# A change to a kernel

A Trainium2 kernel in Tile for eight cores. Each change is traced through the code before it is run; then its result is given, and at the end why.

## The reference

~~~python
import math
import jax, jax.numpy as jnp
from jax import lax
import numpy as np
D_MODEL = 1024
BATCH = 1
SEQ = 2048
DEPTH = 2
HEAD_DIM = 64
N_HEADS_SB = 4
N_HEADS_DIL = 12
W_SB = N_HEADS_SB * HEAD_DIM
W_DIL = N_HEADS_DIL * HEAD_DIM
MIX_WIDTH = W_SB + W_DIL
IN_COLS = 4 * W_SB + 4 * W_DIL
DIL_PATTERNS = ((128, 1), (512, 4), (2048, 16))
ROPE_THETA = 500000.0
ROPE_DIM = HEAD_DIM // 4
BLOCK = 128
EPS = 1e-6
kernel_name = "hybrid_stickbreak_dilated_gated"
def _rmsnorm(x, g):
    xf = x.astype(jnp.float32)
    y = xf * lax.rsqrt(jnp.mean(xf * xf, axis=-1, keepdims=True) + EPS)
    return (y * g.astype(jnp.float32)).astype(x.dtype)
def _partial_rope(x, pos):
    half = ROPE_DIM // 2
    inv_freq = 1.0 / (ROPE_THETA ** (jnp.arange(half, dtype=jnp.float32) * 2.0 / ROPE_DIM))
    ang = pos.astype(jnp.float32)[:, None] * inv_freq[None, :]
    cos = jnp.cos(ang)[None, :, None, :]
    sin = jnp.sin(ang)[None, :, None, :]
    xf = x.astype(jnp.float32)
    x1 = xf[..., :half]
    x2 = xf[..., half:ROPE_DIM]
    rot = jnp.concatenate([x1 * cos - x2 * sin, x2 * cos + x1 * sin], axis=-1)
    return jnp.concatenate([rot, xf[..., ROPE_DIM:]], axis=-1).astype(x.dtype)
def _stick_breaking(q, k, v):
    B, S, H, Dh = q.shape
    nblk = S // BLOCK
    scale = 1.0 / math.sqrt(Dh)
    qt = q.transpose(0, 2, 1, 3)
    kt = k.transpose(0, 2, 1, 3)
    vt = v.transpose(0, 2, 1, 3)
    idx = jnp.arange(BLOCK)
    tri_in = (idx[:, None] > idx[None, :]).astype(jnp.float32)
    blk_idx = jnp.arange(nblk)
    tri_blk = (blk_idx[:, None] > blk_idx[None, :]).astype(jnp.float32)
    outs = []
    for i in range(nblk):
        nk = i + 1
        lk = nk * BLOCK
        qblk = qt[:, :, i * BLOCK:(i + 1) * BLOCK]
        z = jnp.einsum('bhqd,bhkd->bhqk', qblk, kt[:, :, :lk],
                       preferred_element_type=jnp.float32) * scale
        qpos = i * BLOCK + idx
        mask = jnp.arange(lk)[None, :] < qpos[:, None]
        ls_z = jax.nn.log_sigmoid(z)
        log_surv = jnp.where(mask, ls_z - z, 0.0)
        lsb = log_surv.reshape(B, H, BLOCK, nk, BLOCK)
        within = jnp.einsum('bhqnj,js->bhqns', lsb, tri_in,
                            precision=lax.Precision.HIGHEST)
        totals = jnp.sum(lsb, axis=-1)
        later = jnp.einsum('bhqm,mn->bhqn', totals, tri_blk[:nk, :nk],
                           precision=lax.Precision.HIGHEST)
        acc = (within + later[..., None]).reshape(B, H, BLOCK, lk)
        a = jnp.where(mask, jnp.exp(ls_z + acc), 0.0)
        o = jnp.einsum('bhqk,bhkd->bhqd', a, vt[:, :, :lk],
                       preferred_element_type=jnp.float32)
        outs.append(o.astype(q.dtype))
    o = jnp.concatenate(outs, axis=2)
    return o.transpose(0, 2, 1, 3)
def _dilated_window(q, k, v, window, dilation):
    B, S, H, Dh = q.shape
    r = dilation
    span = window // r
    L = S // r
    nb = -(-L // BLOCK)
    Lp = nb * BLOCK
    scale = 1.0 / math.sqrt(Dh)
    def to_blocks(t):
        t = t.reshape(B, L, r, H, Dh).transpose(0, 2, 1, 3, 4)
        t = jnp.pad(t, ((0, 0), (0, 0), (0, Lp - L), (0, 0), (0, 0)))
        return t.reshape(B, r, nb, BLOCK, H, Dh)
    def with_prev(t):
        prev = jnp.concatenate([jnp.zeros_like(t[:, :, :1]), t[:, :, :-1]], axis=2)
        return jnp.concatenate([prev, t], axis=3)
    qb = to_blocks(q)
    kk = with_prev(to_blocks(k))
    vv = with_prev(to_blocks(v))
    i = jnp.arange(BLOCK)[:, None]
    j = jnp.arange(2 * BLOCK)[None, :]
    n = jnp.arange(nb)[:, None, None]
    dist = BLOCK + i - j
    mask = (dist >= 0) & (dist <= span) & ((n > 0) | (j >= BLOCK))
    mask = mask[None, None, :, None]
    s = jnp.einsum('brnqhd,brnkhd->brnhqk', qb, kk,
                   preferred_element_type=jnp.float32) * scale
    s = jnp.where(mask, s, -jnp.inf)
    m = jnp.max(s, axis=-1, keepdims=True)
    p = jnp.exp(s - m)
    l = jnp.sum(p, axis=-1, keepdims=True)
    o = jnp.einsum('brnhqk,brnkhd->brnqhd', p, vv,
                   preferred_element_type=jnp.float32)
    o = o / jnp.transpose(l, (0, 1, 2, 4, 3, 5))
    log_den = (m + jnp.log(l))[..., 0].transpose(0, 1, 2, 4, 3)
    o = o.reshape(B, r, Lp, H, Dh)[:, :, :L].transpose(0, 2, 1, 3, 4).reshape(B, S, H, Dh)
    log_den = log_den.reshape(B, r, Lp, H)[:, :, :L].transpose(0, 2, 1, 3).reshape(B, S, H)
    return o, log_den
def _dilated_mixture(q, k, v):
    outs, dens = [], []
    for window, dilation in DIL_PATTERNS:
        o, ld = _dilated_window(q, k, v, window, dilation)
        outs.append(o)
        dens.append(ld)
    outs = jnp.stack(outs, axis=0)
    alpha = jax.nn.softmax(jnp.stack(dens, axis=0), axis=0)
    return jnp.sum(alpha[..., None] * outs, axis=0).astype(q.dtype)
def setup_float32(seed: int = 0) -> dict:
    key = jax.random.key(0)
    ks = jax.random.split(key, 6)
    x = jax.random.normal(ks[0], (BATCH, SEQ, D_MODEL), jnp.float32)
    norm_g = 1.0 + 0.02 * jax.random.normal(ks[1], (DEPTH, D_MODEL), jnp.float32)
    w_in = jax.random.normal(ks[2], (DEPTH, D_MODEL, IN_COLS), jnp.float32) * D_MODEL ** -0.5
    q_norm_g = 1.0 + 0.02 * jax.random.normal(ks[3], (DEPTH, HEAD_DIM), jnp.float32)
    k_norm_g = 1.0 + 0.02 * jax.random.normal(ks[4], (DEPTH, HEAD_DIM), jnp.float32)
    w_out = jax.random.normal(ks[5], (DEPTH, MIX_WIDTH, D_MODEL), jnp.float32) * (
        MIX_WIDTH ** -0.5 * (2 * DEPTH) ** -0.5)
    return {"x": x, "norm_g": norm_g, "w_in": w_in, "q_norm_g": q_norm_g,
            "k_norm_g": k_norm_g, "w_out": w_out}
def reference_float32(x, norm_g, w_in, q_norm_g, k_norm_g, w_out):
    B, S, _ = x.shape
    pos = jnp.arange(S)
    cuts = np.cumsum([W_SB] * 4 + [W_DIL] * 3).tolist()
    for layer in range(DEPTH):
        h = _rmsnorm(x, norm_g[layer])
        proj = jnp.einsum('bsd,dc->bsc', h, w_in[layer])
        qa, ka, va, ga, qd, kd, vd, gd = jnp.split(proj, cuts, axis=-1)
        heads = lambda t, n: t.reshape(B, S, n, HEAD_DIM)
        oa = _stick_breaking(heads(qa, N_HEADS_SB), heads(ka, N_HEADS_SB), heads(va, N_HEADS_SB))
        oa = oa.reshape(B, S, W_SB) * jax.nn.silu(ga)
        qd = _partial_rope(_rmsnorm(heads(qd, N_HEADS_DIL), q_norm_g[layer]), pos)
        kd = _partial_rope(_rmsnorm(heads(kd, N_HEADS_DIL), k_norm_g[layer]), pos)
        od = _dilated_mixture(qd, kd, heads(vd, N_HEADS_DIL))
        od = od.reshape(B, S, W_DIL) * jax.nn.silu(gd)
        y = jnp.einsum('bsc,cd->bsd', jnp.concatenate([oa, od], axis=-1), w_out[layer])
        x = x + y.astype(x.dtype)
    return x
_drawn_inputs = setup_float32
def setup_float32(seed=0):
    import zlib
    import numpy as np
    out = dict(_drawn_inputs(seed))
    spreads = {}
    factors = {'norm_g': 8.0, 'q_norm_g': 8.0, 'k_norm_g': 8.0}
    for name, (base, spread) in spreads.items():
        noise = np.random.default_rng([zlib.crc32(name.encode()), seed]).standard_normal(out[name].shape)
        drawn = base * np.exp(spread * noise) if base else spread * noise
        out[name] = __import__('jax').numpy.asarray(drawn.astype(out[name].dtype))
    for name, factor in factors.items():
        out[name] = (out[name] * factor).astype(out[name].dtype)
    return out
def setup_inputs():
    return {k: jnp.asarray(v).astype(jnp.bfloat16) for k, v in setup_float32(0).items()}
def reference(**inputs):
    out = reference_float32(**{k: v.astype(jnp.float32) for k, v in inputs.items()})
    return jax.tree.map(lambda v: v.astype(jnp.bfloat16), out)
~~~

## The kernel

This version passes the check below. Parts that the changes do not touch are left out, as marked.

~~~python
import numpy as np
import ml_dtypes
import concourse.bass as bass
from concourse import mybir
from concourse.kernels.custom_comms.mesh import tile_mesh_allgather_device, tile_mesh_alltoall_device
ALL = ("core_a", "core_b", "hbm")
GROUPS = [list(range(8))]
NEG = -1.0e30
EPS = 1e-6
ZMAX = 40.0
def input_shard_spec():
    return {"x": (None, ALL, None)}
def _constants():
    f32 = np.float32
    bf = ml_dtypes.bfloat16
    i = np.arange(128)
    add = lambda ok: np.where(ok, 0.0, NEG)
    def band(q, k):
        d = q[:, None] - k[None, :]
        return (d >= 0) & (d <= 128)
    mask = add(band(128 + i, np.arange(256))).astype(f32)
    t2 = add(band(np.arange(256), i)).T
    t1 = t2[:, :128]
    maskt = np.concatenate([t2, t2, t1, t1, t1, t1], 1).astype(bf)
    mb, mbt, msb = [], [], []
    for par in range(2):
        q = 512 + 2 * i + par
        ks = [384 + i, 512 + i, 640 + i]
        mb.append(add(band(q, np.concatenate(ks))))
        mbt.append(np.concatenate([add(band(q, ks[1])).T, add(band(q, ks[2])).T, add(band(q + 256, ks[2])).T], 1))
        strict = lambda kk: add(q[:, None] > kk[None, :]).T
        msb.append(np.concatenate([strict(ks[1]), strict(ks[2])], 1))
    mb = np.stack(mb).astype(f32)
    mbt = np.stack(mbt).astype(bf)
    msb = np.stack(msb).astype(bf)
    inv = (1.0 / (np.float32(500000.0) ** (np.arange(8, dtype=f32) * np.float32(2.0) / np.float32(16)))).astype(f32)
    ang = np.arange(2048, dtype=f32)[:, None] * inv[None, :]
    C = np.ones((64, 2048), f32)
    S = np.zeros((64, 2048), f32)
# ... lines 40 to 56 left out
    def regroup(n):
        p = np.zeros((128, 128), f32)
        p[i, (i % n) * (128 // n) + i // n] = 1.0
        return p
# ... lines 61 to 66 left out
def kernel(tc, ins, outs):
    nc = tc.nc
    dt = mybir.dt
    f32, fr, f16, b16 = dt.float32, dt.float32r, dt.float16, dt.bfloat16
    AF = mybir.ActivationFunctionType
    OP = mybir.AluOpType
    V, SC, G, PE, SY = nc.vector, nc.scalar, nc.gpsimd, nc.tensor, nc.sync
# ... lines 74 to 82 left out
    with st:
        cp = st.enter_context(tc.sbuf_pool(name="cp", bufs=1))
# ... lines 85 to 87 left out
        po = st.enter_context(tc.psum_pool(name="po", bufs=2))
        dr = st.enter_context(tc.tile_pool(name="dr", bufs=2, space=bass.MemoryType.DRAM))
        def ps_mm(name="mm"):
            return pm.tile([128, 512], f32, name="mm")
        turn = [0]
        def ps_p():
            turn[0] += 1
            return ps_mm() if turn[0] % 2 else po.tile([128, 512], f32, name="o")
        def ps_z():
            return pz.tile([128, 512], f32, name="sz")
        xt = cp.tile([128, 2, 1024], f32, name="xt")
        KA = cp.tile([128, 2048], fr, name="KA")
        KB = cp.tile([128, 2048], fr, name="KB")
        QA = cp.tile([128, 2048], fr, name="QA")
        QB = cp.tile([128, 1024], fr, name="QB")
        KBo = cp.tile([128, 1024], fr, name="KBo")
        KS = cp.tile([128, 2048], fr, name="KS")
        QS = cp.tile([128, 1024], fr, name="QS")
        vrecv = cp.tile([128, 8, 2, 192], f16, name="vrecv")
        grecv = cp.tile([128, 8, 256], f16, name="grecv")
        wp = st.enter_context(tc.sbuf_pool(name="wp", bufs=4))
        rope = cp.tile([128, 2, 256], f32, name="rope")
        mats = cp.tile([128, 640], fr, name="mats")
        mask = cp.tile([128, 256], f32, name="mask")
        maskt = cp.tile([128, 1024], b16, name="maskt")
        mb = cp.tile([128, 384], f32, name="mb")
        mbt = cp.tile([128, 384], b16, name="mbt")
        msb = cp.tile([128, 256], b16, name="msb")
        eyeb = cp.tile([128, 128], b16, name="eyeb")
        eyeh = cp.tile([128, 128], f16, name="eyeh")
        perms = cp.tile([128, 512], f32, name="perms")
        delta = cp.tile([128, 16], f32, name="delta")
        eps = cp.tile([128, 1], f32, name="eps")
        zero = cp.tile([128, 512], f16, name="zero")
        gcol = cp.tile([128, 4], f32, name="gcol")
        gq = cp.tile([128, 4], b16, name="gq")
        gb = cp.tile([128, 2, 1024], b16, name="gb")
        last = {}
        def warm(n, operand):
            p = ps_z()
            for _ in range(n):
                last["pe"] = PE.matmul(p[:], lhsT=operand[:, 0:128], rhs=operand[:, 0:512], start=True, stop=True).ins
        perm, bones, tri, ones, eyer = [mats[:, 128 * k:128 * k + 128] for k in range(5)]
        V.memset(eps[:], EPS)
        CHUNKS = [1792, 3328, 2048, 3584, 2304, 256, 1024, 3840, 1280, 768, 1536, 0, 512, 2560, 2816, 3072]
        W = {}
        def wslice(l, j):
            return w_in[l].rearrange("(k p) c -> p k c", p=128)[:, :, CHUNKS[j]:CHUNKS[j] + 256]
        def prefetch_w(l, j):
            W[l, j] = wp.tile([128, 8, 256], fr, name="wb")
            G.dma_start(out=W[l, j][:], in_=wslice(l, j))
        def load_w(l, j, stage):
            if j >= 16:
                return
            W[l, j] = t = wp.tile([128, 8, 256], fr, name="wb")
# ... lines 143 to 147 left out
        def norm_rows(l, i, src, gb, hT, np_):
            junk = np_.tile([128, 512], fr, name="sq", bufs=1)[:].bitcast(f16)
            h = np_.tile([128, 1024], fr, name="h", bufs=2)
            ss = np_.tile([128, 2], f32, name="ss", bufs=2)
# ... lines 152 to 159 left out
            for half in range(2):
# ... lines 161 to 164 left out
                (SC.copy if half else V.tensor_copy)(hT[:, half * 4:half * 4 + 4, i:256:2],
                                                     p[:].rearrange("p (k f) -> p k f", k=4))
        def v1(t, b, nb=1):
            return t[:, b * 128:(b + nb) * 128]
        def v2(t, res, n, nb=1):
            return t[:, n * 512 + res:(n + nb) * 512:4]
        def v2o(t, e, n, nb=1):
            return t[:, n * 256 + e:(n + nb) * 256:2]
        def v3(t, p):
            return t[:, p::t.shape[1] // 128]
        vslot = v1
        for l in range(2):
            with tc.sbuf_pool(name=f"p1_{l}", bufs=1) as p1, contextlib.ExitStack() as st_l:
                hT = p1.tile([128, 8, 256], fr, name="hT")
                def stage():
                    return p1.tile([128, 8, 256], b16, name="stg", bufs=4)
# ... lines 181 to 218 left out
                def k8(t):
                    return t[0:64].rearrange("p (r f) -> p r f", r=8)
# ... lines 221 to 223 left out
                def a2a(n, src):
                    inc = cc.remote_dma_broadcast_einops(dsts[n], src, remote_sem=cc.sems[n], rearrange="R p S f -> S p R f")
                    cc.wait_inc(cc.sems[n], inc, acquire=[dsts[n]])
                def sbuf_k():
                    return p1.tile([64, 8, 256], fr, name="sk", bufs=3)
# ... lines 229 to 242 left out
                def bc(t):
                    return t.unsqueeze(1).to_broadcast([128, 2, 256])
                def two(t):
                    return t[:].rearrange("p (b f) -> p b f", b=2)
                def qk_norm(p, gc):
                    sq = p1.tile([128, 512], fr, name="sq", bufs=1)
                    qg = p1.tile([128, 512], fr, name="qg", bufs=1)
                    SC.activation(sq[:], p[:], AF.Square)
                    SC.activation(qg[:], p[:], AF.Identity, scale=gc)
                    t1 = p1.tile([128, 512], f32, name="t1", bufs=2)
                    t2 = p1.tile([128, 512], f32, name="t2")
# ... lines 254 to 257 left out
                    rr = p1.tile([128, 512], f32, name="rr", bufs=2)
# ... lines 259 to 264 left out
                def heads(j):
                    return [(4 * (j % 3) + 2 * b + o // 64, o, b) for b in range(2) for o in (0, 64)]
                def parity(t):
                    return t.rearrange("p (c i) -> p i c", i=2)
                gQ, gK = gcol[:, 2 * l:2 * l + 1], gcol[:, 2 * l + 1:2 * l + 2]
                sKA, sKB = sbuf_k(), sbuf_k()
                sG = p1.tile([128, 8, 256], f16, name="sG")
# ... lines 272 to 294 left out
                def g_chunk(j, c):
                    p = proj(j)
                    eg = p1.tile([128, 512], f32, name="t1", bufs=2)
# ... lines 298 to 329 left out
                sQB = p1.tile([64, 8, 128], fr, name="sq2", bufs=2)
# ... lines 331 to 342 left out
                sQS = p1.tile([64, 8, 128], fr, name="sq2", bufs=2)
# ... lines 344 to 349 left out
                sV = p1.tile([128, 8, 2, 192], f16, name="sV")
# ... lines 351 to 366 left out
            with tc.sbuf_pool(name=f"p2_{l}", bufs=1) as p2:
                va = p2.tile([128, 3, 16, 128], f16, name="va")
                vb1 = p2.tile([128, 16, 128], f16, name="vb1")
                vb23 = p2.tile([128, 2, 8, 128], f16, name="vb23")
                vs = p2.tile([128, 16, 128], f16, name="vs")
                wo = p2.tile([128, 8, 1024], b16, name="wo")
                osend = p2.tile([128, 8, 256], f16, name="osend")
                recv = p2.tile([128, 8, 256], f16, name="recv")
# ... lines 375 to 378 left out
                vd = dr.tile([2048, 128], f16, name="vd")
# ... lines 380 to 393 left out
                mA = p2.tile([128, 48], f32, name="mA")
                mB = p2.tile([128, 48], f32, name="mB")
                G.memset(mB[:], 0.0)
                def rowmax(p, off, width, mk, dst):
                    junk = p2.tile([128, 384], b16, name="jk", bufs=2)
                    V.tensor_tensor_reduce(out=junk[:, 0:width], in0=p[:, off:off + width], in1=mk, scale=1.0, scalar=-3.0e38,
                                           op0=OP.add, op1=OP.max, accum_out=dst)
                def combine(m, Q, g):
                    p = ps_mm()
                    pj = perms[:, 0:128] if g == 16 else perms[:, 384:512]
                    PE.matmul(p[0:16, 0:128], lhsT=m[:, 0:16], rhs=pj, start=True, stop=True)
                    PE.matmul(p[0:16, 128:256], lhsT=m[:, 16:32], rhs=perms[:, 128:256], start=True, stop=True)
                    PE.matmul(p[0:16, 256:384], lhsT=m[:, 32:48], rhs=perms[:, 256:384], start=True, stop=True)
                    mt = p2.tile([16, 384], f32, name="mt", bufs=2)
                    V.tensor_copy(mt[:], p[0:16, 0:384])
                    d = dr.tile([16, 384], f32, name="md")
                    SY.dma_start(out=d[:], in_=mt[:])
                    Y = p2.tile([128, 3, 128], f32, name="Y", bufs=2)
                    hi = slice(64, 64 + g)
                    SY.dma_start(out=Y[hi, 0].rearrange("p (b j) -> p b j", b=g), in_=d[0:g, 0:128].rearrange("b (q j) -> q b j", q=g))
                    e = g // 4
                    for a in range(4):
                        SY.dma_start(out=Y[64 + a * e:64 + a * e + e, 1].rearrange("p (n j) -> p n j", n=4),
                                     in_=d[0:4 * e, 128 + 32 * a:160 + 32 * a].rearrange("(e n) j -> e n j", n=4))
                    last["sync"] = SY.dma_start(out=Y[hi, 2], in_=d[0:g, 256:384]).ins
                    V.tensor_tensor(out=Y[hi, 0], in0=Y[hi, 0], in1=Y[hi, 1], op=OP.max)
                    V.tensor_tensor(out=Y[hi, 0], in0=Y[hi, 0], in1=Y[hi, 2], op=OP.max)
                    V.tensor_tensor(out=Q[hi].rearrange("p (j q) -> p j q", q=g),
                                    in0=Y[hi, 0].unsqueeze(2).to_broadcast([g, 128, g]),
                                    in1=delta[hi, 0:g].unsqueeze(1).to_broadcast([g, 128, g]), op=OP.mult)
                def pass1():
                  for p3 in range(0, 16, 4):
                    yield
# ... lines 427 to 487 left out
                def stick():
                    for half in range(2):
                        os_ = pos.tile([128, 512], f32, name="os")
                        A = None
                        mlast = 8 * half + 7
                        for m in range(mlast, -1, -1):
                            yield
                            t0 = max(m // 2, 4 * half)
                            c0 = (t0 - 4 * half) * 128
                            L = 512 - c0
                            qs = slice(t0 * 128, 4 * half * 128 + 512)
                            diag = m // 2 >= 4 * half
                            p = ps_z()
                            PE.matmul(p[:, c0:512], lhsT=v1(KS, m), rhs=QS[:, qs], start=True, stop=not diag, skip_group_check=True)
                            if diag:
                                PE.matmul(p[:, c0:c0 + 128], lhsT=eyeb[:], rhs=msb[:, (m % 2) * 128:(m % 2) * 128 + 128], start=False, stop=True, skip_group_check=True)
                            zc = p2.tile([128, 512], fr, name="zc", bufs=2)
                            V.tensor_scalar(out=zc[:, c0:512], in0=p[:, c0:512], scalar1=ZMAX, scalar2=None, op0=OP.min)
                            e = p2.tile([128, 512], f32, name="e", bufs=2)
                            SC.activation(e[:, c0:512], zc[:, c0:512].bitcast(f32), AF.Exp)
                            sp = p2.tile([128, 512], fr, name="sp", bufs=2)
                            SC.activation(sp[:, c0:512], e[:, c0:512], AF.Ln, bias=1.0)
                            pw = ps_z()
                            PE.matmul(pw[:, c0:512], lhsT=eyer, rhs=zc[:, c0:512], start=True, stop=False, skip_group_check=True)
                            PE.matmul(pw[:, c0:512], lhsT=tri, rhs=sp[:, c0:512], start=False, stop=A is None, skip_group_check=True)
                            if A is not None:
                                ca = A[1]
                                PE.matmul(pw[:, ca:512], lhsT=ones, rhs=A[0][:, ca:512], start=False, stop=True, skip_group_check=True)
                            P = p2.tile([128, 512], f16, name="Ps", bufs=2)
                            SC.activation(P[:, c0:512], pw[:, c0:512], AF.Exp)
                            PE.matmul(os_[:, c0:512], lhsT=vs[:, m, :], rhs=P[:, c0:512], start=(m == mlast), stop=(m == 0), skip_group_check=True)
                            if m > 0:
                                An = p2.tile([128, 512], fr, name="A", bufs=2)
                                if A is None:
                                    G.memset(An[:].bitcast(f32), 0.0)
                                    G.tensor_copy(An[:, c0:512], sp[:, c0:512].bitcast(f32))
                                else:
                                    if A[1] > c0:
                                        G.tensor_copy(An[:, c0:A[1]], sp[:, c0:A[1]].bitcast(f32))
                                    last["pool"] = G.tensor_tensor(out=An[:, A[1]:512], in0=A[0][:, A[1]:512].bitcast(f32), in1=sp[:, A[1]:512].bitcast(f32), op=OP.add).ins
                                A = (An, c0)
                        s = slice(1024 + half * 512, 1024 + half * 512 + 512)
                        V.tensor_tensor(out=osend[64:128, 4 * half:4 * half + 4, 128:256], in0=os_[64:128].rearrange("p (t f) -> p t f", t=4),
                                        in1=grecv[64:128, 4 * half:4 * half + 4, 128:256], op=OP.mult)
                def interleave(a, b, ratio):
                    due = 0.0
                    for _ in a:
                        due += ratio
                        while due >= 1.0:
                            next(b, None)
                            due -= 1.0
                sb_gen = stick()
                interleave(pass1(), sb_gen, 0.35)
                combine(mB, QB, 8)
                for _ in range(3):
                    next(sb_gen, None)
                with tc.issue_after(last["sync"]):
                    for q in range(8):
# ... lines 546 to 553 left out
                def o_bank():
                    o = po.tile([128, 512], f32, name="o")
                    PE.matmul(o[:], lhsT=zero[:, 0:128], rhs=zero[:], start=True, stop=False, skip_group_check=True)
                    return o
                def acc(o, lhsT, rhs):
                    last["pv"] = PE.matmul(o, lhsT=lhsT, rhs=rhs, start=False, stop=False, skip_group_check=True).ins
                def finish(o, orow, lrow, gs, emit):
                    den = p2.tile([128, 512], f32, name="den", bufs=2)
                    rows = slice(orow, orow + 64)
                    SC.activation(den[rows], o[lrow:lrow + 64], AF.Ln)
                    SC.activation(den[rows], den[rows], AF.Exp, scale=-1.0)
                    V.tensor_tensor(out=den[rows].rearrange("p (t f) -> p t f", f=gs.shape[2]), in0=den[rows].rearrange("p (t f) -> p t f", f=gs.shape[2]), in1=gs, op=OP.mult)
                    emit(den[rows])
                def pass2():
                    PA3 = p2.tile([128, 16, 128], f16, name="PA3")
                    for p3 in range(0, 16, 4):
                        yield
                        p = ps_mm()
                        PE.matmul(p[:], lhsT=eyeb[:], rhs=maskt[:, 512:1024], start=True, stop=False, skip_group_check=True)
                        for k in range(4):
                            acc(p[:, k * 128:k * 128 + 128], v3(KA, p3 + k), v3(QA, p3 + k))
                        SC.activation(PA3[:, p3:p3 + 4], p[:].rearrange("p (b f) -> p b f", b=4), AF.Exp)
                    oa = o_bank()
                    for n in range(4):
                        oa_next = o_bank() if n < 3 else None
                        banks = {n: oa, n + 1: oa_next}
                        for q in range(16):
                            acc(oa[:, q::16], va[:, 2, q, :], PA3[:, q, n * 32:n * 32 + 32])
                        def o1(b):
                            return banks[b // 4][:, (b % 4) * 128:(b % 4) * 128 + 128]
                        for b in range(4 * n, 4 * n + 4, 2):
                            yield
                            p = ps_mm()
                            w = 384 if b == 14 else 512
                            PE.matmul(p[:, 0:w], lhsT=eyeb[:], rhs=maskt[:, 0:w], start=True, stop=False, skip_group_check=True)
                            for k in range(2):
                                acc(p[:, k * 256:k * 256 + 128], v1(KA, b + k), v1(QA, b + k))
                                if b + k < 15:
                                    acc(p[:, k * 256 + 128:k * 256 + 256], v1(KA, b + k), v1(QA, b + k + 1))
                            P = p2.tile([128, 512], f16, name="P", bufs=4)
                            SC.activation(P[:, 0:w], p[:, 0:w], AF.Exp)
                            for k in range(2):
# ... lines 596 to 599 left out
                        def o2(res, m):
                            return banks[m][:, res::4]
                        if n < 3:
                            for rp in range(0, 4, 2):
                                yield
                                p = ps_mm()
                                PE.matmul(p[:], lhsT=eyeb[:], rhs=maskt[:, 0:512], start=True, stop=False, skip_group_check=True)
                                for k in range(2):
                                    acc(p[:, k * 256:k * 256 + 256], v2(KA, rp + k, n), v2(QA, rp + k, n, 2))
                                P = p2.tile([128, 512], f16, name="P", bufs=4)
                                SC.activation(P[:], p[:], AF.Exp)
                                for k in range(2):
                                    for d in range(2):
                                        acc(o2(rp + k, n + d), va[:, 1, (rp + k) * 4 + n, :],
                                            P[:, k * 256 + d * 128:k * 256 + d * 128 + 128])
                        else:
                            yield
                            p = ps_mm()
                            PE.matmul(p[:], lhsT=eyeb[:], rhs=maskt[:, 512:1024], start=True, stop=False, skip_group_check=True)
                            for k in range(4):
                                acc(p[:, k * 128:k * 128 + 128], v2(KA, k, 3), v2(QA, k, 3))
                            P = p2.tile([128, 512], f16, name="P", bufs=4)
                            SC.activation(P[:], p[:], AF.Exp)
                            for k in range(4):
                                acc(o2(k, 3), va[:, 1, k * 4 + 3, :], P[:, k * 128:k * 128 + 128])
                        s = slice(n * 512, n * 512 + 512)
                        def emitA(gr, o=oa, n=n):
                            V.tensor_tensor(out=osend[0:64, 2 * n:2 * n + 2].rearrange("p h f -> p (h f)"), in0=o[0:64], in1=gr, op=OP.mult)
                        finish(oa, 0, 64, grecv[0:64, 2 * n:2 * n + 2, :], emitA)
                        oa = oa_next
                    PB3 = p2.tile([128, 8, 128], f16, name="PB3")
                    for p3 in range(0, 8, 4):
                        yield
                        p = ps_mm()
                        PE.matmul(p[:], lhsT=eyeb[:], rhs=maskt[:, 512:1024], start=True, stop=False, skip_group_check=True)
                        for k in range(4):
                            acc(p[:, k * 128:k * 128 + 128], v3(KBo, p3 + k), v3(QB, p3 + k))
                        SC.activation(PB3[:, p3:p3 + 4], p[:].rearrange("p (b f) -> p b f", b=4), AF.Exp)
                    ob = [o_bank(), o_bank()]
                    def ob1(t):
                        return ob[t // 4][:, (t % 4) * 128:(t % 4) * 128 + 128]
                    def ob2(e, n):
                        return ob[n // 2][:, (n % 2) * 256 + e:(n % 2) * 256 + 256:2]
                    for q in range(8):
                        for m in range(2):
                            acc(ob[m][:, q::8], vb23[:, 1, q, :], PB3[:, q, m * 64:m * 64 + 64])
                    for t in range(8):
                        yield
                        p = ps_mm()
                        w = 256 if t == 7 else 384
                        PE.matmul(p[:, 0:w], lhsT=eyeb[:], rhs=mbt[:, 0:w], start=True, stop=False, skip_group_check=True)
                        acc(p[:, 0:128], v1(KB, 2 * t), vslot(QB, t))
                        acc(p[:, 128:256], v1(KB, 2 * t + 1), vslot(QB, t))
                        if t < 7:
                            acc(p[:, 256:384], v1(KB, 2 * t + 1), vslot(QB, t + 1))
                        P = p2.tile([128, 512], f16, name="P", bufs=4)
                        SC.activation(P[:, 0:w], p[:, 0:w], AF.Exp)
                        pv = lambda c: P[:, c * 128:c * 128 + 128]
                        acc(ob1(t), vb1[:, 2 * t, :], pv(0))
                        acc(ob1(t), vb1[:, 2 * t + 1, :], pv(1))
                        if t < 7:
                            acc(ob1(t + 1), vb1[:, 2 * t + 1, :], pv(2))
                    for n in range(3):
                        yield
                        p = ps_mm()
                        PE.matmul(p[:], lhsT=eyeb[:], rhs=maskt[:, 0:512], start=True, stop=False, skip_group_check=True)
                        for e in range(2):
                            acc(p[:, e * 256:e * 256 + 256], v2o(KBo, e, n), v2o(QB, e, n, 2))
                        P = p2.tile([128, 512], f16, name="P", bufs=4)
                        SC.activation(P[:], p[:], AF.Exp)
                        for e in range(2):
                            for d in range(2):
                                acc(ob2(e, n + d), vb23[:, 0, e * 4 + n, :], P[:, e * 256 + d * 128:e * 256 + d * 128 + 128])
                    yield
                    p = ps_mm()
                    PE.matmul(p[:, 0:256], lhsT=eyeb[:], rhs=maskt[:, 512:768], start=True, stop=False, skip_group_check=True)
                    for e in range(2):
                        acc(p[:, e * 128:e * 128 + 128], v2o(KBo, e, 3), v2o(QB, e, 3))
                    P = p2.tile([128, 512], f16, name="P", bufs=4)
                    SC.activation(P[:, 0:256], p[:, 0:256], AF.Exp)
                    for e in range(2):
                        acc(ob2(e, 3), vb23[:, 0, e * 4 + 3, :], P[:, e * 128:e * 128 + 128])
                    for m in range(2):
                        def emitB(gr, o=ob[m], m=m):
                            V.tensor_tensor(out=osend[64:128, 4 * m:4 * m + 4, 0:128], in0=o[64:128].rearrange("p (t f) -> p t f", t=4),
                                            in1=gr.rearrange("p (t f) -> p t f", t=4), op=OP.mult)
                        s = slice(m * 512, m * 512 + 512)
                        finish(ob[m], 64, 0, grecv[64:128, 4 * m:4 * m + 4, 0:128], emitB)
                interleave(pass2(), sb_gen, 0.34)
                for _ in sb_gen:
                    pass
                with tc.issue_after(last["pv"]):
                    warm(22, zero)
                tile_mesh_alltoall_device(tc, recv[:], osend[:], replica_groups=GROUPS)
                for i in range(2):
                    for c in range(2):
                        cs = slice(c * 512, c * 512 + 512)
                        pa, pb = ps_mm(), ps_mm()
                        for k in range(8):
                            PE.matmul(pa[:], lhsT=recv[0:64, k, i:256:2], rhs=wo[0:64, k, cs], start=(k == 0), stop=(k == 7))
                            pr, kind = k % 4, k // 4
                            last["op"] = PE.matmul(pb[:], lhsT=recv[64:128, 2 * pr + i, kind * 128:kind * 128 + 128], rhs=wo[64:128, k, cs], start=(k == 0), stop=(k == 7)).ins
                        V.tensor_tensor(out=xt[:, i, cs], in0=xt[:, i, cs], in1=pa[:], op=OP.add)
                        V.tensor_tensor(out=xt[:, i, cs], in0=xt[:, i, cs], in1=pb[:], op=OP.add)
            if l == 0:
                with tc.issue_after(last["op"]):
                    warm(16, zero)
        with tc.sbuf_pool(name="fin", bufs=1) as fp:
            for i in range(2):
                xo = fp.tile([128, 1024], b16, name="xo", bufs=2)
                V.tensor_copy(xo[:], xt[:, i, :])
                full = fp.tile([128, 8, 1024], b16, name="full", bufs=2)
                tile_mesh_allgather_device(tc, full[:], xo[:], "R p f -> S p R f", replica_groups=GROUPS)
                for R in range(8):
                    rows = out[0, R * 256:R * 256 + 256, :].rearrange("(p i) d -> i p d", i=2)
                    (SY if R % 2 else SC).dma_start(out=rows[i], in_=full[:, R, :])
~~~

## The check

Each version is built for the chip and then run in the instruction-level simulator with its race detector on. The run must end, and the outputs must be finite and agree with the reference within bounds. A version can fail by a data race, a semaphore race, a deadlock, NaN or inf, wrong values, a read of memory that it has not written, or a refusal by the build. The simulator fills memory that was never written with NaN and refuses most reads of bytes that still belong to an earlier tile. Tile gives a tile its slot at its first write; tiles of one tag take their slots in the order in which the code first writes them, while other ready work may be reordered; a deadlock over slots is found when the kernel is built.

## Change 1, to the kernel above

~~~diff
--- before.py
+++ after.py
@@ -21,7 +21,8 @@
     mask = add(band(128 + i, np.arange(256))).astype(f32)
     t2 = add(band(np.arange(256), i)).T
     t1 = t2[:, :128]
-    maskt = np.concatenate([t2, t2, t1, t1, t1, t1], 1).astype(bf)
+    cap = lambda m: np.where(m == 0.0, 10.0, NEG).astype(bf)
+    maskt = cap(np.concatenate([t2, t2, t1, t1, t1, t1], 1))
     mb, mbt, msb = [], [], []
     for par in range(2):
         q = 512 + 2 * i + par
@@ -31,7 +32,7 @@
         strict = lambda kk: add(q[:, None] > kk[None, :]).T
         msb.append(np.concatenate([strict(ks[1]), strict(ks[2])], 1))
     mb = np.stack(mb).astype(f32)
-    mbt = np.stack(mbt).astype(bf)
+    mbt = cap(np.stack(mbt))
     msb = np.stack(msb).astype(bf)
     inv = (1.0 / (np.float32(500000.0) ** (np.arange(8, dtype=f32) * np.float32(2.0) / np.float32(16)))).astype(f32)
     ang = np.arange(2048, dtype=f32)[:, None] * inv[None, :]
@@ -173,6 +174,7 @@
         def v3(t, p):
             return t[:, p::t.shape[1] // 128]
         vslot = v1
+        ccs = contextlib.ExitStack()
         for l in range(2):
             with tc.sbuf_pool(name=f"p1_{l}", bufs=1) as p1, contextlib.ExitStack() as st_l:
                 hT = p1.tile([128, 8, 256], fr, name="hT")
@@ -537,7 +539,7 @@
                             next(b, None)
                             due -= 1.0
                 sb_gen = stick()
-                interleave(pass1(), sb_gen, 0.35)
+                interleave(pass1(), sb_gen, 0.55)
                 combine(mB, QB, 8)
                 for _ in range(3):
                     next(sb_gen, None)
@@ -551,46 +553,52 @@
                     with tc.issue_after(last["pool"]):
                         for j in range(4):
                             prefetch_w(1, j)
-                def o_bank():
+                def acc(o, lhsT, rhs, start=False):
+                    last["pv"] = PE.matmul(o, lhsT=lhsT, rhs=rhs, start=start, stop=False, skip_group_check=True).ins
+                def score(p, lhsT, rhs):
+                    PE.matmul(p, lhsT=lhsT, rhs=rhs, start=True, stop=True, skip_group_check=True)
+                def cap(P, m):
+                    V.tensor_tensor(out=P, in0=P, in1=m, op=OP.min)
+                def oa_bank(n):
                     o = po.tile([128, 512], f32, name="o")
-                    PE.matmul(o[:], lhsT=zero[:, 0:128], rhs=zero[:], start=True, stop=False, skip_group_check=True)
+                    for q in range(16):
+                        acc(o[:, q::16], va[:, 2, q, :], PA3[0][:, q, n * 32:n * 32 + 32], start=(q == 0))
                     return o
-                def acc(o, lhsT, rhs):
-                    last["pv"] = PE.matmul(o, lhsT=lhsT, rhs=rhs, start=False, stop=False, skip_group_check=True).ins
+                PA3 = [None]
                 def finish(o, orow, lrow, gs, emit):
                     den = p2.tile([128, 512], f32, name="den", bufs=2)
                     rows = slice(orow, orow + 64)
                     SC.activation(den[rows], o[lrow:lrow + 64], AF.Ln)
                     SC.activation(den[rows], den[rows], AF.Exp, scale=-1.0)
-                    V.tensor_tensor(out=den[rows].rearrange("p (t f) -> p t f", f=gs.shape[2]), in0=den[rows].rearrange("p (t f) -> p t f", f=gs.shape[2]), in1=gs, op=OP.mult)
-                    emit(den[rows])
+                    og = p2.tile([128, 512], f32, name="og", bufs=2)
+                    f = gs.shape[2]
+                    V.tensor_tensor(out=og[rows].rearrange("p (t f) -> p t f", f=f), in0=o[rows].rearrange("p (t f) -> p t f", f=f), in1=gs, op=OP.mult)
+                    emit(og[rows], den[rows])
                 def pass2():
-                    PA3 = p2.tile([128, 16, 128], f16, name="PA3")
+                    PA3[0] = p2.tile([128, 16, 128], f16, name="PA3")
                     for p3 in range(0, 16, 4):
                         yield
                         p = ps_mm()
-                        PE.matmul(p[:], lhsT=eyeb[:], rhs=maskt[:, 512:1024], start=True, stop=False, skip_group_check=True)
                         for k in range(4):
-                            acc(p[:, k * 128:k * 128 + 128], v3(KA, p3 + k), v3(QA, p3 + k))
-                        SC.activation(PA3[:, p3:p3 + 4], p[:].rearrange("p (b f) -> p b f", b=4), AF.Exp)
-                    oa = o_bank()
+                            score(p[:, k * 128:k * 128 + 128], v3(KA, p3 + k), v3(QA, p3 + k))
+                        pa3 = PA3[0][:, p3:p3 + 4].rearrange("p b f -> p (b f)")
+                        cap(p[:], maskt[:, 512:1024])
+                        SC.activation(pa3, p[:], AF.Exp)
+                    oa = oa_bank(0)
                     for n in range(4):
-                        oa_next = o_bank() if n < 3 else None
+                        oa_next = oa_bank(n + 1) if n < 3 else None
                         banks = {n: oa, n + 1: oa_next}
-                        for q in range(16):
-                            acc(oa[:, q::16], va[:, 2, q, :], PA3[:, q, n * 32:n * 32 + 32])
                         def o1(b):
                             return banks[b // 4][:, (b % 4) * 128:(b % 4) * 128 + 128]
                         for b in range(4 * n, 4 * n + 4, 2):
                             yield
                             p = ps_mm()
                             w = 384 if b == 14 else 512
-                            PE.matmul(p[:, 0:w], lhsT=eyeb[:], rhs=maskt[:, 0:w], start=True, stop=False, skip_group_check=True)
                             for k in range(2):
-                                acc(p[:, k * 256:k * 256 + 128], v1(KA, b + k), v1(QA, b + k))
-                                if b + k < 15:
-                                    acc(p[:, k * 256 + 128:k * 256 + 256], v1(KA, b + k), v1(QA, b + k + 1))
+                                wk = 256 if b + k < 15 else 128
+                                score(p[:, k * 256:k * 256 + wk], v1(KA, b + k), QA[:, (b + k) * 128:(b + k) * 128 + wk])
                             P = p2.tile([128, 512], f16, name="P", bufs=4)
+                            cap(p[:, 0:w], maskt[:, 0:w])
                             SC.activation(P[:, 0:w], p[:, 0:w], AF.Exp)
                             for k in range(2):
                                 for d in range(2):
@@ -603,10 +611,10 @@
                             for rp in range(0, 4, 2):
                                 yield
                                 p = ps_mm()
-                                PE.matmul(p[:], lhsT=eyeb[:], rhs=maskt[:, 0:512], start=True, stop=False, skip_group_check=True)
                                 for k in range(2):
-                                    acc(p[:, k * 256:k * 256 + 256], v2(KA, rp + k, n), v2(QA, rp + k, n, 2))
+                                    score(p[:, k * 256:k * 256 + 256], v2(KA, rp + k, n), v2(QA, rp + k, n, 2))
                                 P = p2.tile([128, 512], f16, name="P", bufs=4)
+                                cap(p[:], maskt[:, 0:512])
                                 SC.activation(P[:], p[:], AF.Exp)
                                 for k in range(2):
                                     for d in range(2):
@@ -615,101 +623,98 @@
                         else:
                             yield
                             p = ps_mm()
-                            PE.matmul(p[:], lhsT=eyeb[:], rhs=maskt[:, 512:1024], start=True, stop=False, skip_group_check=True)
                             for k in range(4):
-                                acc(p[:, k * 128:k * 128 + 128], v2(KA, k, 3), v2(QA, k, 3))
+                                score(p[:, k * 128:k * 128 + 128], v2(KA, k, 3), v2(QA, k, 3))
                             P = p2.tile([128, 512], f16, name="P", bufs=4)
+                            cap(p[:], maskt[:, 512:1024])
                             SC.activation(P[:], p[:], AF.Exp)
                             for k in range(4):
                                 acc(o2(k, 3), va[:, 1, k * 4 + 3, :], P[:, k * 128:k * 128 + 128])
                         s = slice(n * 512, n * 512 + 512)
-                        def emitA(gr, o=oa, n=n):
-                            V.tensor_tensor(out=osend[0:64, 2 * n:2 * n + 2].rearrange("p h f -> p (h f)"), in0=o[0:64], in1=gr, op=OP.mult)
+                        def emitA(og, rec, n=n):
+                            G.tensor_tensor(out=osend[0:64, 2 * n:2 * n + 2].rearrange("p h f -> p (h f)"), in0=og, in1=rec, op=OP.mult)
                         finish(oa, 0, 64, grecv[0:64, 2 * n:2 * n + 2, :], emitA)
                         oa = oa_next
                     PB3 = p2.tile([128, 8, 128], f16, name="PB3")
                     for p3 in range(0, 8, 4):
                         yield
                         p = ps_mm()
-                        PE.matmul(p[:], lhsT=eyeb[:], rhs=maskt[:, 512:1024], start=True, stop=False, skip_group_check=True)
                         for k in range(4):
-                            acc(p[:, k * 128:k * 128 + 128], v3(KBo, p3 + k), v3(QB, p3 + k))
-                        SC.activation(PB3[:, p3:p3 + 4], p[:].rearrange("p (b f) -> p b f", b=4), AF.Exp)
-                    ob = [o_bank(), o_bank()]
+                            score(p[:, k * 128:k * 128 + 128], v3(KBo, p3 + k), v3(QB, p3 + k))
+                        pb3 = PB3[:, p3:p3 + 4].rearrange("p b f -> p (b f)")
+                        cap(p[:], maskt[:, 512:1024])
+                        SC.activation(pb3, p[:], AF.Exp)
+                    ob = []
+                    for m in range(2):
+                        ob.append(po.tile([128, 512], f32, name="o"))
+                        for q in range(8):
+                            acc(ob[m][:, q::8], vb23[:, 1, q, :], PB3[:, q, m * 64:m * 64 + 64], start=(q == 0))
                     def ob1(t):
                         return ob[t // 4][:, (t % 4) * 128:(t % 4) * 128 + 128]
                     def ob2(e, n):
                         return ob[n // 2][:, (n % 2) * 256 + e:(n % 2) * 256 + 256:2]
-                    for q in range(8):
-                        for m in range(2):
-                            acc(ob[m][:, q::8], vb23[:, 1, q, :], PB3[:, q, m * 64:m * 64 + 64])
+                    def finishB(m):
+                        def emitB(og, rec):
+                            V.tensor_tensor(out=osend[64:128, 4 * m:4 * m + 4, 0:128], in0=og.rearrange("p (t f) -> p t f", t=4),
+                                            in1=rec.rearrange("p (t f) -> p t f", t=4), op=OP.mult)
+                        finish(ob[m], 64, 0, grecv[64:128, 4 * m:4 * m + 4, 0:128], emitB)
+                    for n in range(4):
+                        yield
+                        p = ps_mm()
+                        P = p2.tile([128, 512], f16, name="P", bufs=4)
+                        nd, w = (2, 512) if n < 3 else (1, 256)
+                        for e in range(2):
+                            score(p[:, e * nd * 128:(e + 1) * nd * 128], v2o(KBo, e, n), v2o(QB, e, n, nd))
+                        cap(p[:, 0:w], maskt[:, 0:512] if n < 3 else maskt[:, 512:768])
+                        SC.activation(P[:, 0:w], p[:, 0:w], AF.Exp)
+                        for e in range(2):
+                            for d in range(nd):
+                                c0 = (e * nd + d) * 128
+                                acc(ob2(e, n + d), vb23[:, 0, e * 4 + n, :], P[:, c0:c0 + 128])
                     for t in range(8):
                         yield
                         p = ps_mm()
                         w = 256 if t == 7 else 384
-                        PE.matmul(p[:, 0:w], lhsT=eyeb[:], rhs=mbt[:, 0:w], start=True, stop=False, skip_group_check=True)
-                        acc(p[:, 0:128], v1(KB, 2 * t), vslot(QB, t))
-                        acc(p[:, 128:256], v1(KB, 2 * t + 1), vslot(QB, t))
+                        score(p[:, 0:128], v1(KB, 2 * t), vslot(QB, t))
+                        score(p[:, 128:w], v1(KB, 2 * t + 1), QB[:, t * 128:t * 128 + w - 128])
+                        P = p2.tile([128, 512], f16, name="P", bufs=4)
+                        cap(p[:, 0:w], mbt[:, 0:w])
+                        SC.activation(P[:, 0:w], p[:, 0:w], AF.Exp)
+                        acc(ob1(t), vb1[:, 2 * t, :], P[:, 0:128])
+                        acc(ob1(t), vb1[:, 2 * t + 1, :], P[:, 128:256])
                         if t < 7:
-                            acc(p[:, 256:384], v1(KB, 2 * t + 1), vslot(QB, t + 1))
-                        P = p2.tile([128, 512], f16, name="P", bufs=4)
-                        SC.activation(P[:, 0:w], p[:, 0:w], AF.Exp)
-                        pv = lambda c: P[:, c * 128:c * 128 + 128]
-                        acc(ob1(t), vb1[:, 2 * t, :], pv(0))
-                        acc(ob1(t), vb1[:, 2 * t + 1, :], pv(1))
-                        if t < 7:
-                            acc(ob1(t + 1), vb1[:, 2 * t + 1, :], pv(2))
-                    for n in range(3):
-                        yield
-                        p = ps_mm()
-                        PE.matmul(p[:], lhsT=eyeb[:], rhs=maskt[:, 0:512], start=True, stop=False, skip_group_check=True)
-                        for e in range(2):
-                            acc(p[:, e * 256:e * 256 + 256], v2o(KBo, e, n), v2o(QB, e, n, 2))
-                        P = p2.tile([128, 512], f16, name="P", bufs=4)
-                        SC.activation(P[:], p[:], AF.Exp)
-                        for e in range(2):
-                            for d in range(2):
-                                acc(ob2(e, n + d), vb23[:, 0, e * 4 + n, :], P[:, e * 256 + d * 128:e * 256 + d * 128 + 128])
-                    yield
-                    p = ps_mm()
-                    PE.matmul(p[:, 0:256], lhsT=eyeb[:], rhs=maskt[:, 512:768], start=True, stop=False, skip_group_check=True)
-                    for e in range(2):
-                        acc(p[:, e * 128:e * 128 + 128], v2o(KBo, e, 3), v2o(QB, e, 3))
-                    P = p2.tile([128, 512], f16, name="P", bufs=4)
-                    SC.activation(P[:, 0:256], p[:, 0:256], AF.Exp)
-                    for e in range(2):
-                        acc(ob2(e, 3), vb23[:, 0, e * 4 + 3, :], P[:, e * 128:e * 128 + 128])
-                    for m in range(2):
-                        def emitB(gr, o=ob[m], m=m):
-                            V.tensor_tensor(out=osend[64:128, 4 * m:4 * m + 4, 0:128], in0=o[64:128].rearrange("p (t f) -> p t f", t=4),
-                                            in1=gr.rearrange("p (t f) -> p t f", t=4), op=OP.mult)
-                        s = slice(m * 512, m * 512 + 512)
-                        finish(ob[m], 64, 0, grecv[64:128, 4 * m:4 * m + 4, 0:128], emitB)
+                            acc(ob1(t + 1), vb1[:, 2 * t + 1, :], P[:, 256:384])
+                        if t == 3:
+                            finishB(0)
+                    finishB(1)
                 interleave(pass2(), sb_gen, 0.34)
                 for _ in sb_gen:
                     pass
                 with tc.issue_after(last["pv"]):
                     warm(22, zero)
                 tile_mesh_alltoall_device(tc, recv[:], osend[:], replica_groups=GROUPS)
+                if l == 1:
+                    full = [wp.tile([128, 8, 256], fr, name="wb")[:].bitcast(b16) for _ in range(4)]
+                    fin = ccs.enter_context(tc.collective(replica_groups=GROUPS, shared_outs=full, sems=4, stream="fin"))
                 for i in range(2):
                     for c in range(2):
                         cs = slice(c * 512, c * 512 + 512)
-                        pa, pb = ps_mm(), ps_mm()
+                        pa, pb = ps_p(), ps_p()
                         for k in range(8):
                             PE.matmul(pa[:], lhsT=recv[0:64, k, i:256:2], rhs=wo[0:64, k, cs], start=(k == 0), stop=(k == 7))
                             pr, kind = k % 4, k // 4
                             last["op"] = PE.matmul(pb[:], lhsT=recv[64:128, 2 * pr + i, kind * 128:kind * 128 + 128], rhs=wo[64:128, k, cs], start=(k == 0), stop=(k == 7)).ins
                         V.tensor_tensor(out=xt[:, i, cs], in0=xt[:, i, cs], in1=pa[:], op=OP.add)
-                        V.tensor_tensor(out=xt[:, i, cs], in0=xt[:, i, cs], in1=pb[:], op=OP.add)
+                        if l == 0:
+                            V.tensor_tensor(out=xt[:, i, cs], in0=xt[:, i, cs], in1=pb[:], op=OP.add)
+                        else:
+                            n = 2 * i + c
+                            xo = p2.tile([128, 512], b16, name="xo", bufs=4)
+                            V.tensor_tensor(out=xo[:], in0=xt[:, i, cs], in1=pb[:], op=OP.add)
+                            inc = fin.remote_dma_broadcast_einops(full[n], xo[:], remote_sem=fin.sems[n], repeat="R p f -> S p R f")
+                            fin.wait_inc(fin.sems[n], inc, acquire=[full[n]])
+                            (SC if c else SY).dma_start(out=out[0].rearrange("(r p i) d -> i p r d", r=8, i=2)[i, :, :, cs], in_=full[n])
+            ccs.close()
             if l == 0:
                 with tc.issue_after(last["op"]):
                     warm(16, zero)
-        with tc.sbuf_pool(name="fin", bufs=1) as fp:
-            for i in range(2):
-                xo = fp.tile([128, 1024], b16, name="xo", bufs=2)
-                V.tensor_copy(xo[:], xt[:, i, :])
-                full = fp.tile([128, 8, 1024], b16, name="full", bufs=2)
-                tile_mesh_allgather_device(tc, full[:], xo[:], "R p f -> S p R f", replica_groups=GROUPS)
-                for R in range(8):
-                    rows = out[0, R * 256:R * 256 + 256, :].rearrange("(p i) d -> i p d", i=2)
-                    (SY if R % 2 else SC).dma_start(out=rows[i], in_=full[:, R, :])
~~~

### Trace

1. Hunks in order.
   - `_constants`: `maskt` and `mbt` become 10/NEG tables through `cap`, same shapes and dtype.
   - `ccs` is a new ExitStack before the layer loop.
   - `interleave(pass1(), sb_gen, 0.55)` replaces 0.35.
   - `o_bank` goes. `acc` gains `start`; `score`, `cap`, `oa_bank` and the holder `PA3` are new.
   - `finish` gains tag `og` (2 bufs). `emitA` moves to GpSimd.
   - Every score block of `pass2` loses its mask matmul and gains a VectorE min in tag `mm`.
   - `ob` is started by the `q` loop, the `v2o` loop moves ahead of the `t` loop, and `finishB(0)` is emitted at `t == 3`.
   - The output projection uses `ps_p`. Layer 1 takes four `wb` tiles as `full`, four semaphores and tag `xo` (4 bufs). Pool `fin` goes.

2. Mask values. A visible entry is 0 before `cap` and becomes 10.0, exact in bf16; a hidden one stays NEG. `min(score, 10)` returns the score if it is at most 10; `min(score, NEG)` is NEG and Exp gives 0. Can a visible score exceed 10? `combine` takes the max over three patterns and writes it times `delta` into rows 64 onward of Q, which shifts scores by their row maximum. The sign table of `delta` is left out, but those rows are unchanged. Even exp(10), about 22026, fits f16. The table is equivalent.

3. Score groups. With `b = 0`, k=0 writes columns 0:256 from Q columns 0:256, and k=1 writes 256:512 from Q 128:384. These are the blocks the old code wrote separately. With `b = 14`, k=0 writes 0:256, k=1 has `wk = 128` and writes 256:384, so `w = 384` is covered. Does `start=True` at k=1 destroy k=0? The Trainium skill's PSUM page says it clears status bits over the bank and leaves the data. Nothing later accumulates there, so each block is finished by one matmul.

4. `cap(p[:, 0:w], ...)` on VectorE has one PSUM input, one SBUF bf16 input and an fp32 PSUM output. The PSUM page allows one PSUM tensor input and 4-byte writes. PE write, VectorE rewrite and ScalarE read are on one tile, so Tile orders them. `[128, 512]` matches `maskt[:, 512:1024]`, and `pa3` flattens four contiguous 128-column blocks to 512.

5. `oa_bank(n)`: q=0 writes columns 0,16,…,496 (32 of them) with start, clearing the bits of the bank in all four quadrants. Trips q=1..15 find clear bits and overwrite their own columns; q=15 ends at 511. All 512 columns are then set, and later `acc` calls add. Could a later q run before q=0 and lose its bit? They go to one tile on one engine, PE, in code order, and its matmuls complete in program order; the written-bit rule is met. For `ob`, 8 trips of 64 columns give 512, likewise.

6. Slots of tag `o`, two. n=0: `oa_bank(0)` and `oa_bank(1)` take both. The n=0 `finish` is emitted before n=1 asks for `oa_bank(2)`, so slot 0 is released by earlier instructions. n=2 takes `oa_bank(3)` after bank 1 is finished; n=3 takes none. `ob[0]` and `ob[1]` follow the finishes of banks 2 and 3. No cycle. The bank 1 spill from block 3 (d=1) comes after bank 1 is started.

7. B reordering. n=0: e=0 writes p 0:256, e=1 256:512. n=3: `nd = 1`, p 0:128 and 128:256, with `maskt[:, 512:768]`. t=0: p 0:128, then 128:384 from QB 0:256; t=7: 128:256 from QB 896:1024. Is `ob[0]` complete at `t == 3`? Its last contributions are `ob1(3)` at t=2 and t=3; all `ob2` work precedes. At t=3 the spill goes to `ob1(4)`, in `ob[1]`. It is complete.

8. `finish`: previously o × (gs × 1/l), now (o × gs) × 1/l, the same product. `og` is f32 `[64, 512]` on the same rows as `den`. For A, `gs` is `[64,2,256]`, f=256; for B `[64,4,128]`, f=128. The GpSimd `emitA` reads only `og`, `den` and writes `osend`, all SBUF, so its PSUM ban is respected. ScalarE and VectorE now both read `o`, in different partition halves: different quadrants, and Tile orders the pair too.

9. Ratio 0.55 moves stick steps earlier. Is anything read too early? Stick reads KS, QS, vs and grecv; the exchanges sit inside `p1`, whose `st_l` closes before `p2`. The loading of `vs` is left out, but the first stick step already needed it before. `next(b, None)` tolerates exhaustion.

10. The tail. `full[n]` is `[128, 8, 256]` fr seen as bf16, `[128, 8, 512]`; `xo` is `[128, 512]`, so "R p f -> S p R f" matches. Four tiles in four `wb` slots live at once; their previous holders are layer-1 weights consumed in `p1`. Peers' slots are declared by `shared_outs=full`. Within this collective each `fin.sems[n]` serves one broadcast and one `wait_inc` with `acquire`, so no wait there can be met by another of its transfers. The output DMA reads `full[n]` after that wait. Row (r p i) is R·256+2p+i, as in the removed code, and n = 2i+c covers all four quarters. `ccs.close()` at l=0 is empty; at l=1 it follows the last wait.

11. `pa, pb = ps_p(), ps_p()` alternates `mm` and `o`; the `ob` tiles are released. The last add has one PSUM input and bf16 SBUF output.

12. Space in bytes per partition.
   - `cp`: five of 8192 = 40960, three of 4096 → 53248, vrecv 59392, grecv 63488, rope 65536, mats 68096, mask, maskt, mb, mbt, msb → 73984, eyes 74496, perms 76544, delta, eps, zero, gcol, gq → 77660, gb 81756. With `wp` 32768: 114524.
   - `p2`: V tiles 24576, wo 40960, osend/recv 49152, mA/mB 49536, jk 51072, mt 54144, Y 57216, zc/e/sp 69504, Ps 71552, A 75648, den 79744, PA3 83840, P 87936, PB3 89984, og 94080, xo 98176.
   - Sum 212700; rounding three tiny tiles to 32 bytes gives 212768. The SBUF page's usable size is about 208 KiB. It fits narrowly on printed tiles. Tiles in left-out `pass1` lines, if any, cannot be counted.

13. Weighing. No fault follows from the printed lines. The riskiest new access is the remote write into recycled `wb` slots, closed by `shared_outs=full` with `wait_inc(..., acquire=[full[n]])`; the narrow space total is the main doubt, which would show as a build refusal. The forecast is a pass.

Verdict before the run: it passes the check (chance of passing: 71 in 100).

### Result

The version passed the check.

## Why change 1 passed

A near version produced NaN or inf:

~~~text
concourse.bass_interp.WorkerFailure: Worker process crashed during simulation: 1 (exit code 1), 2 (exit code 1), 3 (exit code 1), 4 (exit code 1), 5 (exit code 1), 6 (exit code 1), 7 (exit code 1), 8 (exit code 1)
Worker 1 raised bass_rust.NonfiniteError: dt.float32@mm_1550_set:[[512, 128], [1, 512]]_acted has 9 nonfinite elements, 0.01373291015625%
(The other workers' errors are in this exception's `raised`, and on stderr.)
~~~

From that version to this one (the hunks that bear on the fault; 5 others are left out):

~~~diff
--- before.py
+++ after.py
@@ -22,5 +22,5 @@
     t2 = add(band(np.arange(256), i)).T
     t1 = t2[:, :128]
-    cap = lambda m: np.where(m == 0.0, 2.0, 0.0).astype(np.float16)
+    cap = lambda m: np.where(m == 0.0, 10.0, NEG).astype(bf)
     maskt = cap(np.concatenate([t2, t2, t1, t1, t1, t1], 1))
     mb, mbt, msb = [], [], []
@@ -563,5 +563,5 @@
                     o = po.tile([128, 512], f32, name="o")
                     for q in range(16):
-                        acc(o[:, q::16], va[:, 2, q, :], PA3[0][:, q, n * 32:n * 32 + 32], start=True)
+                        acc(o[:, q::16], va[:, 2, q, :], PA3[0][:, q, n * 32:n * 32 + 32], start=(q == 0))
                     return o
                 PA3 = [None]
@@ -583,6 +583,6 @@
                             score(p[:, k * 128:k * 128 + 128], v3(KA, p3 + k), v3(QA, p3 + k))
                         pa3 = PA3[0][:, p3:p3 + 4].rearrange("p b f -> p (b f)")
+                        cap(p[:], maskt[:, 512:1024])
                         SC.activation(pa3, p[:], AF.Exp)
-                        cap(pa3, maskt[:, 512:1024])
                     oa = oa_bank(0)
                     for n in range(4):
@@ -599,6 +599,6 @@
                                 score(p[:, k * 256:k * 256 + wk], v1(KA, b + k), QA[:, (b + k) * 128:(b + k) * 128 + wk])
                             P = p2.tile([128, 512], f16, name="P", bufs=4)
+                            cap(p[:, 0:w], maskt[:, 0:w])
                             SC.activation(P[:, 0:w], p[:, 0:w], AF.Exp)
-                            cap(P[:, 0:w], maskt[:, 0:w])
                             for k in range(2):
                                 for d in range(2):
@@ -615,6 +615,6 @@
                                     score(p[:, k * 256:k * 256 + 256], v2(KA, rp + k, n), v2(QA, rp + k, n, 2))
                                 P = p2.tile([128, 512], f16, name="P", bufs=4)
+                                cap(p[:], maskt[:, 0:512])
                                 SC.activation(P[:], p[:], AF.Exp)
-                                cap(P[:], maskt[:, 0:512])
                                 for k in range(2):
                                     for d in range(2):
~~~

The easiest break is where the mask is applied. In this version `cap(p[:], maskt[:, 512:1024])` stands before `SC.activation(pa3, p[:], AF.Exp)`. A hidden score becomes NEG and its Exp is 0. A visible one is shifted by its row maximum and stays below 10 (the sign of that shift is in left-out lines).

The near version ran Exp on raw scores and capped afterwards with 2.0 or 0.0. A hidden key, such as a later one, need not count in the row maximum, so that maximum does not bound its score. Exp overflows before any min can act. The message fits: an `mm` tile, `_acted`, 9 nonfinite elements (9 of 65536, the printed 0.0137%). It does not name the block; any full-width one is likely. That rule comes from code order and the message.

The second difference is `start=(q == 0)` against `start=True` on every `q`. By the PSUM page each start clears the whole bank's written bits. After q=15 only its columns would be set, and the later `acc` calls would overwrite the other columns' sums. The near run stopped on the overflow, so no output shows this effect. In this version the first `q` clears and the other 15 find clear bits in their own columns.

The trace in hindsight. The forecast was right. Steps 2 and 5 decided it: the NEG minimum before Exp, and one start per bank. 

Recounted, step 12 holds: 114524 + 98176 = 212700, plus 68 for three tiny tiles is 212768, just under about 208 KiB. Tiles in left-out lines stayed open there; the build's success settles that the whole fits.

Step 2 rested on the unseen sign of `delta` and on left-out K rows. Step 10's claim that the former `wb` holders were consumed rested on left-out `load_w` lines, and peers' slots on `shared_outs=full`; `acquire=[full[n]]` orders only this core's later accesses. The clean simulator run supports both but says nothing about the chip.

To carry over. When a mask moves from an additive matmul to a min around Exp, check that the min precedes Exp, since hidden scores are not bounded by the row maximum; when a zeroing matmul is dropped and later matmuls over the same partitions still add to every column of the bank, check that only the first matmul of the bank has start.
